# A change to a kernel

A Trainium2 kernel in Tile. Each change is traced through the code before it is run; then its result is given, and at the end why.

## The inputs

From the reference program:

~~~python
D_MODEL = 1024
BATCH = 1
SEQ = 512
DEPTH = 2
HEAD_DIM = 64
Q_BLOCK = 128
SCALE = HEAD_DIM ** -0.5
A_HEADS = 4
B_HEADS = 6
C_HEADS = 6
D_PAIRS = ((128, 1), (512, 4), (2048, 16))
D_GROUPS = len(D_PAIRS)
D_HEADS_PER_GROUP = 2
D_HEADS = D_GROUPS * D_HEADS_PER_GROUP
N_BRANCH = 4
FFN_HIDDEN = 2816
REL_BUCKETS = 32
REL_MAX_DIST = 128
REL_HEADS = A_HEADS + D_HEADS
RMS_EPS = 1e-6
NEG_INF = -1e30
IN_SPLITS = (
    A_HEADS * 2 * HEAD_DIM, A_HEADS * 2 * HEAD_DIM, A_HEADS * 2 * HEAD_DIM,
    B_HEADS * HEAD_DIM, B_HEADS * HEAD_DIM, B_HEADS * HEAD_DIM,
    C_HEADS * HEAD_DIM, C_HEADS * HEAD_DIM, C_HEADS * HEAD_DIM, C_HEADS,
    D_HEADS * HEAD_DIM, D_HEADS * HEAD_DIM, D_HEADS * HEAD_DIM,
    N_BRANCH * D_MODEL,
)
D_IN = sum(IN_SPLITS)
BRANCH_WIDTHS = (A_HEADS * 2 * HEAD_DIM, B_HEADS * HEAD_DIM, C_HEADS * HEAD_DIM, D_HEADS_PER_GROUP * HEAD_DIM)
kernel_name = 'hybrid_gated_parallel_mixers'
_drawn_inputs = setup_inputs
def setup_inputs(seed: int = 0) -> dict:
    key = jax.random.key(seed)
    ks = iter(jax.random.split(key, 32))
    L, D = DEPTH, D_MODEL
    def nrm(shape, scale):
        return jax.random.normal(next(ks), shape, jnp.float32) * scale
    def gain(shape):
        return 1.0 + nrm(shape, 0.02)
    return {
        'x': nrm((BATCH, SEQ, D), 1.0),
        'rel_table': nrm((REL_BUCKETS, REL_HEADS), 0.2),
        'ffn1_norm': gain((L, D)),
        'ffn1_w_in': nrm((L, D, 2 * FFN_HIDDEN), D ** -0.5),
        'ffn1_w_out': nrm((L, FFN_HIDDEN, D), FFN_HIDDEN ** -0.5),
        'mix_norm': gain((L, D)),
        'w_in': nrm((L, D, D_IN), D ** -0.5),
        'gate_bias': nrm((L, N_BRANCH * D), 0.02),
        'forget_bias': 2.0 + nrm((L, C_HEADS), 0.1),
        'a_q_norm': gain((L, HEAD_DIM)),
        'a_k_norm': gain((L, HEAD_DIM)),
        'a_lambda': nrm((L, 4, HEAD_DIM), 0.1),
        'a_subln': gain((L, 2 * HEAD_DIM)),
        'c_q_norm': gain((L, HEAD_DIM)),
        'c_k_norm': gain((L, HEAD_DIM)),
        'd_q_norm': gain((L, HEAD_DIM)),
        'd_k_norm': gain((L, HEAD_DIM)),
        'w_branch': jnp.concatenate([nrm((L, w, D), w ** -0.5) for w in BRANCH_WIDTHS], axis=1),
        'w_out': nrm((L, D, D), D ** -0.5),
        'ffn2_norm': gain((L, D)),
        'ffn2_w_in': nrm((L, D, 2 * FFN_HIDDEN), D ** -0.5),
        'ffn2_w_out': nrm((L, FFN_HIDDEN, D), FFN_HIDDEN ** -0.5),
    }
def setup_inputs(seed=0):
    import zlib
    import numpy as np
    out = dict(_drawn_inputs(seed))
    spreads = {}
    factors = {'ffn1_norm': 4.053,
     'gate_bias': 8.0,
     'forget_bias': 32.288,
     'a_q_norm': 5.078,
     'a_k_norm': 4.835,
     'a_subln': 16.699,
     'c_q_norm': 8.0,
     'c_k_norm': 8.0,
     'd_q_norm': 8.0,
     'd_k_norm': 8.0,
     'ffn2_norm': 5.795}
    for name, (base, spread) in spreads.items():
        noise = np.random.default_rng([zlib.crc32(name.encode()), seed]).standard_normal(out[name].shape)
        drawn = base * np.exp(spread * noise) if base else spread * noise
        out[name] = __import__('jax').numpy.asarray(drawn.astype(out[name].dtype))
    for name, factor in factors.items():
        out[name] = (out[name] * factor).astype(out[name].dtype)
    return out
~~~

## The kernel

This version passes the check below. Parts that the changes do not touch are left out, as marked.

~~~python
import math
from contextlib import ExitStack
import numpy as np
import concourse.bass as bass
import concourse.tile as tile
from concourse import mybir
from concourse._compat import with_exitstack
from concourse.masks import make_identity
F32 = mybir.dt.float32
F32R = mybir.dt.float32r
BF16 = mybir.dt.bfloat16
AF = mybir.ActivationFunctionType
ALU = mybir.AluOpType
AX = mybir.AxisListType
PSUM = bass.MemoryType.PSUM
DRAM = bass.MemoryType.DRAM
P = 128
D = 1024
S = 512
L = 2
HID = 2816
NK = D // P
NH = HID // P
# ... lines 24 to 29 stand in the diff
OFF = dict(aq=0, ak=512, av=1024, bq=1536, bk=1920, bv=2304, cq=2688, ck=3072, cv=3456,
           dq=3846, dk=4230, dv=4614, gl=4998)
BR_ROW = (0, 512, 896, 1280)
BR_K = (4, 3, 3, 1)
TOK_N = dict(a0=384, a1=384, a2=384, a3=384, bv=384, c0=390, c1=384, c2=384, d0=384, d1=384, d2=384)
UNITS = 2
D_PAIRS = ((128, 1), (512, 4), (2048, 16))
PV = dict(n1=0, nm=8, n2=16, gb=24, aq=56, ak=57, cq=58, ck=59, dq=60, dk=61, sub=62)
NPV = 63
D_W = (256, 128, 128)
D_L = (384, 256, 256)
A_L = 640
# ... lines 42 to 56 left out
    oh = [_one_hot(A_L, 511 - u, 511 - u >= 0)]
# ... lines 58 to 65 left out
    sel = np.zeros((2, P), np.float32)
# ... lines 67 to 70 left out
def trunk_kernel(ctx: ExitStack, tc: tile.TileContext, a, out):
    nc = tc.nc
    cst = ctx.enter_context(tc.tile_pool(name="cst", bufs=1))
    per = ctx.enter_context(tc.tile_pool(name="per", bufs=1))
    wp = ctx.enter_context(tc.tile_pool(name="wp", bufs=4))
    drm = ctx.enter_context(tc.tile_pool(name="drm", bufs=1, space=DRAM))
    psm = ctx.enter_context(tc.tile_pool(name="psm", bufs=4, space=PSUM))
    psa = ctx.enter_context(tc.tile_pool(name="psa", bufs=2, space=PSUM))
    V = nc.vector
    A = nc.scalar
    T = nc.tensor
    ident = cst.tile([P, P], F32, name="ident")
# ... lines 83 to 87 left out
    onec = cst.tile([P, 1], F32, name="onec")
# ... lines 89 to 93 left out
    maskb = cst.tile([P, 2, P], BF16, name="maskb")
    sel = cst.tile([2, P], F32, name="sel")
    pv = cst.tile([P, L, NPV], F32, name="pv")
    fb = cst.tile([P, L, 6], F32, name="fb")
    lamc = cst.tile([P, L], F32, name="lamc")
    skew = {}
    def mm_tile(name):
        return psm.tile([P, S], F32, tag="mm", name=name)
    def s_tile(name):
        return psa.tile([P, S], F32, tag="s", name=name)
    def t_tile(name):
        return psa.tile([P, S], F32, tag="t", name=name)
    def load_split(src, n, name):
        raw = wp.tile([P, CW], F32, tag="raw", name=f"raw{name}", bufs=3)
        nc.sync.dma_start(raw[:, :n], src)
        hi = wp.tile([P, CW], F32R, tag="hi", name=f"hi{name}")
        lo = wp.tile([P, CW], F32R, tag="lo", name=f"lo{name}")
        with tc.high_priority(offset=HP):
# ... lines 112 to 126 left out
    class Norm:
# ... lines 128 to 139 left out
            xh = per.tile([P, S], F32R, tag="xh", name=f"xh{self.name}_{m}", bufs=NK)
            xl = per.tile([P, S], F32R, tag="xl", name=f"xl{self.name}_{m}", bufs=NK)
# ... lines 142 to 145 left out
        def finish(self, cols=False):
# ... lines 147 to 151 left out
            if cols:
# ... lines 153 to 158 left out
                sq = A.activation(self.rc, pc[:, :2 * NT], AF.Sqrt, bias=epsc, scale=1.0 / D)
# ... lines 160 to 166 left out
    def perm_view(x, order):
        return x if order == 0 else x.rearrange("p (j r) -> p r j", r=4)
    def perm_src(x, order):
        return x if order == 0 else x.rearrange("p (r j) -> p r j", r=4)
    def mm3(ps, hi, lo, c, xh, xl, first, last):
        wh = hi[:, c * P:(c + 1) * P]
        wl = lo[:, c * P:(c + 1) * P]
# ... lines 174 to 180 stand in the diff
            hi, lo = load_split(src[:, k0 * P:(k0 + n) * P], n * P, f"{name}_{k0}")
# ... lines 182 to 191 stand in the diff
                chain(pu, w_in[l, j, 1], nrm.xh, nrm.xl, f"u{name}{j}")
                g = fp.tile([P, S], F32, tag="g", name=f"g{name}{j}")
                u = fp.tile([P, S], F32, tag="u", name=f"u{name}{j}")
                V.tensor_tensor(g, pg, nrm.rb, ALU.mult)
                A.activation(g, g, AF.Silu)
                V.tensor_tensor(u, pu, nrm.rb, ALU.mult)
                V.tensor_tensor(u, u, g, ALU.mult)
# ... lines 199 to 204 left out
            for m in range(NK):
                po = mm_tile(f"po{name}{m}")
# ... lines 207 to 211 left out
                    nxt.add(m, x[m], lambda n: fp.tile([P, S], F32, tag="sq", name=n, bufs=2))
    def setup(l0x):
        with tc.tile_pool(name="setup", bufs=2) as sp:
# ... lines 215 to 227 left out
            ls = sp.tile([P, L, 2], F32, name="ls")
            V.tensor_reduce(ls, lp, AX.X, ALU.add)
            A.activation(ls, ls, AF.Exp)
            for l in range(L):
                lam_init = 0.8 - 0.6 * math.exp(-0.3 * l)
                V.tensor_tensor(lamc[:, l:l + 1], ls[:, l, 0:1], ls[:, l, 1:2], ALU.subtract)
                V.tensor_scalar(lamc[:, l:l + 1], lamc[:, l:l + 1], lam_init, None, ALU.add)
                c = PV["sub"]
                V.tensor_scalar(pv[:, l, c:c + 1], pv[:, l, c:c + 1], 1.0 - lam_init, None, ALU.mult)
    def setup_bias():
        with tc.tile_pool(name="setupb", bufs=2) as sp:
            tab = sp.tile([33, 10], F32, name="tab")
# ... lines 240 to 246 stand in the diff
            for g in range(3):
                for h in range(2):
                    jobs.append((AH + 2 * g + h, o, D_L[g], D_W[g], ("d", g, h)))
                o += D_L[g]
            for i, (h, o, ln, w, key) in enumerate(jobs):
                st = sp.tile([33, P], F32, tag="st", name=f"st{i}")
                V.tensor_copy(st, tab[:, h:h + 1].to_broadcast([33, P]))
                row = sp.tile([P, A_L], F32, tag="row", name=f"row{i}")
# ... lines 255 to 263 left out
    def mixer(l, x, nrm, nxt, xs):
        with tc.tile_pool(name=f"mx{l}", bufs=1, reuse_waits="tile") as mp:
            def sb_tile(name):
                return mp.tile([P, S], F32, tag="sb", name=name, bufs=6)
            def st_tile(name, dt=F32R):
                return mp.tile([P, S], dt, tag="st", name=name, bufs=10)
            def bias_tile(name, srcs):
                t = mp.tile([P, S], F32, tag="bias", name=f"bias{l}{name}", bufs=4)
# ... lines 272 to 281 stand in the diff
                        xh = tok_sel(nrm.xh[k], order, t)
                        xl = tok_sel(nrm.xl[k], order, t)
# ... lines 284 to 300 stand in the diff
                        src = ps[t][:, c + 64 * hh:c + 64 * hh + 64]
                        h = dst[:, t, 192 * hh:192 * hh + 64]
                        lo = dst[:, t, 64 + 64 * hh:128 + 64 * hh]
                        A.activation(h, src, AF.Copy, scale=rcol(0, t))
                        V.scalar_tensor_tensor(lo, src, rcol(0, t), h.bitcast(F32), ALU.mult, ALU.subtract)
            def v_tile(name):
                return mp.tile([P, NT, 256], F32R, tag="v", name=f"v{l}{name}", bufs=4)
            def head_norm(tiles, name):
                nh = 4
                n = nh * NT
                ss = mp.tile([P, n], F32, tag="ss", name=f"ss{l}{name}", bufs=2)
                for i, tl in enumerate(tiles):
                    sq = sb_tile(f"hs{l}{name}{i}")
# ... lines 314 to 320 left out
            def feat_psum(tiles, c0, name):
                pt = t_tile(f"pf{l}{name}")
                for t in range(NT):
                    T.transpose(pt[:, t * P:(t + 1) * P], tiles[t][:, c0:c0 + P], ident)
                return pt
# ... lines 326 to 336 left out
            def stack_q(src, gain, name):
                q = [st_tile(f"q{l}{name}{hh}") for hh in range(2)]
                for hh in range(2):
                    r0, r1 = 64 * hh, 64 - 64 * hh
                    hi_of(q[hh][r0:r0 + 64], src, r0, gain)
                    lo_of(q[hh][r1:r1 + 64], src, r0, gain, q[hh][r0:r0 + 64])
                return q
            def stack_k(src, gain, name):
                k = [st_tile(f"k{l}{name}{hh}") for hh in range(2)]
                kl = st_tile(f"kl{l}{name}")
                for hh in range(2):
                    r0, r1 = 64 * hh, 64 - 64 * hh
                    h = k[hh][r0:r0 + 64]
                    hi_of(h, src, r0, gain)
                    lo_of(kl[r0:r0 + 64], src, r0, gain, h)
                    V.tensor_copy(k[hh][r1:r1 + 64], h.bitcast(F32))
                return k + [kl]
            def scores(qs, ks, hh, i, name, mask=None):
                ps = s_tile(f"s{l}{name}")
                n = max(256, (i + 1) * P)
                r0 = 64 * hh
                b = slice(i * P, (i + 1) * P)
                T.matmul(ps[:, :n], qs[hh][:, b], ks[hh][:, :n], start=True, stop=False)
                T.matmul(ps[:, :n], qs[hh][r0:r0 + 64, b], ks[2][r0:r0 + 64, :n], start=False, stop=mask is None)
# ... lines 361 to 388 stand in the diff
                nm = mp.tile([P, 1], F32, tag="nm", name=f"nm{l}{name}", bufs=4)
                V.tensor_scalar(nm, mx, -1.0, None, ALU.mult)
                A.activation(e[:, :w], e[:, :w], AF.Exp, bias=nm, accum_out=lsum)
                return e
            def transposed(e, nb, name):
                pt = t_tile(f"ptr{l}{name}")
# ... lines 395 to 397 left out
            def probs_t(e, nb, name):
                pt = transposed(e, nb, name)
                r = mp.tile([P, 4, 256], F32, tag="ph", name=f"pT{l}{name}", bufs=2)
                r = r.rearrange("p a b -> p (a b)")
                A.activation(r[:, :nb * P], pt, AF.Copy)
                return r
            class Weighted:
                def __init__(self, o, v, hh, name):
                    self.o, self.v, self.hh, self.name = o, v, hh, name
                def row(self, e, i):
                    c = (i % 2) * P
                    nm = f"{self.name}{i}"
                    if c == 0:
                        self.h = mp.tile([P, 4, 256], F32R, tag="ph", name=f"ph{l}{nm}", bufs=2)
                        self.lo = mp.tile([P, 4, 256], F32R, tag="pl", name=f"pl{l}{nm}", bufs=2)
                        nc.gpsimd.memset(self.h[:, i + 1, 0:P].bitcast(F32), 0.0)
                        nc.gpsimd.memset(self.lo[:, i + 1, 0:P].bitcast(F32), 0.0)
                    pt = transposed(e, i + 1, nm).rearrange("p (b q) -> p b q", q=P)
# ... lines 416 to 423 stand in the diff
                        w = self.v[:, b, 128 * self.hh:128 * self.hh + 128]
                        T.matmul(po[:, :256], w, self.h[:, b, :], start=b == 0, stop=False)
                        T.matmul(po[:, :256], w, self.lo[:, b, :], start=False, stop=b == i)
                    r0, r1 = 64 * self.hh, 64 - 64 * self.hh
                    t = mp.tile([P, 256], F32, tag="oc", name=f"oc{l}{self.name}{i}", bufs=1)
                    A.activation(t[r0:r0 + 64], po[r1:r1 + 64, :256], AF.Copy)
                    V.tensor_tensor(self.o[r0:r0 + 64, (i - 1) * P:(i + 1) * P], po[r0:r0 + 64, :256], t[r0:r0 + 64],
                                    ALU.add)
            def raw_o(name):
                return mp.tile([P, NT, P], F32, tag="oraw", name=f"o{l}{name}", bufs=2)
            def heads_t(o, name):
                pt = t_tile(f"pot{l}{name}")
                for t in range(NT):
                    T.transpose(pt[:, t * P:(t + 1) * P], o[:, t, :], ident)
                return pt
            def o_split(src, name, gain=None):
                h = mp.tile([P, S], F32R, tag="oh", name=f"oh{l}{name}", bufs=7)
                lo = mp.tile([P, S], F32R, tag="ol", name=f"ol{l}{name}", bufs=7)
                if gain is None:
                    A.activation(h, src, AF.Copy)
                    V.tensor_tensor(lo, src, h.bitcast(F32), ALU.subtract)
                else:
                    A.activation(h, src, AF.Copy, scale=gain)
                    V.scalar_tensor_tensor(lo, src, gain, h.bitcast(F32), ALU.mult, ALU.subtract)
# ... lines 448 to 458 stand in the diff
                    V.tensor_tensor(g, pg, nrm.rb, ALU.mult)
                    A.activation(g, g, AF.Exp, bias=pv[:, l, c:c + 1], scale=-1.0)
                    A.activation(g, g, AF.Ln, bias=onec)
                    A.activation(g, g, AF.Exp, scale=-1.0)
                if m % per_chunk == 0:
                    n = per_chunk * kb * P
                    wbr[b] = load_split(a[f"w_br{b}"][l][:, m * kb * P:m * kb * P + n], n, f"br{l}{b}{m}")
                hi, lo = wbr[b]
# ... lines 467 to 472 stand in the diff
                        acc.append(t)
                        V.tensor_tensor(t, po, g, ALU.mult)
                    else:
# ... lines 476 to 491 stand in the diff
                        mx = mp.tile([P, 1], F32, tag="mx", name=f"mxA{l}{h}{i}{m}", bufs=4)
                        es.append(softmax_row(ps, bias[:, S - w:], w, ls[:, m:m + 1], mx, f"A{h}{i}{m}"))
                    V.reciprocal(ls[:, 2:4], ls[:, 0:2])
                    V.tensor_tensor(ls[:, 3:4], ls[:, 3:4], lamc[:, l:l + 1], ALU.mult)
# ... lines 496 to 526 stand in the diff
                            V.scalar_tensor_tensor(q, ps, 0.125, nrm.rb, ALU.mult, ALU.mult)
# ... lines 528 to 570 stand in the diff
                    fc = sb_tile(f"fc{l}")
                    V.tensor_tensor_scan(fc[:6], pf[:6, :], zeroc[:6, :].to_broadcast([6, S]), 0.0, ALU.add, ALU.add)
# ... lines 573 to 642 stand in the diff
                V.tensor_tensor(dm, dm, dls[2], ALU.max)
                for g in range(3):
                    V.tensor_tensor(dls[g], dls[g], dm, ALU.subtract)
                    A.activation(dls[g], dls[g], AF.Exp)
                V.tensor_tensor(dm, dls[0], dls[1], ALU.add)
                V.tensor_tensor(dm, dm, dls[2], ALU.add)
# ... lines 649 to 674 stand in the diff
                    h = mp.tile([P, S], F32R, tag="oh", name=f"mh{l}{m}", bufs=7)
                    lo = mp.tile([P, S], F32R, tag="ol", name=f"ml{l}{m}", bufs=7)
                else:
                    h = mp.tile([P, S], F32R, tag="st", name=f"mh{l}{m}", bufs=10)
                    lo = mp.tile([P, S], F32R, tag="st", name=f"ml{l}{m}", bufs=10)
                A.activation(h, acc[m], AF.Copy)
# ... lines 681 to 684 left out
            for m in range(NK):
                xr = sb_tile(f"xr{l}{m}")
                nc.gpsimd.dma_start(xr, xs[m])
                po = mm_tile(f"pmo{l}{m}")
# ... lines 689 to 696 left out
    nrm = Norm(0, "n1", "f1_0")
    with tc.tile_pool(name="first", bufs=2) as fp:
        for m in range(NK):
            t = per.tile([P, S], F32, tag="x", name=f"x{m}", bufs=NK)
            nc.scalar.dma_start(t, a["x"][m])
            x.append(t)
            nrm.add(m, t, lambda n: fp.tile([P, S], F32, tag="sq", name=n))
# ... lines 704 to 716 stand in the diff
        nrm = nxt
        last = l == L - 1
        nxt = None if last else Norm(l + 1, "n1", f"f1_{l + 1}")
        ffn(l, a["f2_in"], a["f2_out"], x, nrm, nxt, f"b{l}", last)
        if not last:
            nxt.finish()
            nrm = nxt
# ... lines 724 to 742 left out
    r["w_bqk"] = _tiles(w[:, :, OFF["bq"]:OFF["bv"]])
    r["w_gate"] = _tiles(w[:, :, OFF["gl"]:])
# ... lines 745 to 747 left out
    r["w_out"] = _tiles(i["w_out"])
# ... lines 749 to 770 left out
~~~

## The check

Each version is built for the chip and then run in the instruction-level simulator with its race detector on. The run must end, and the outputs must be finite and agree with the reference within bounds. A version can fail by a data race, a semaphore race, a deadlock, NaN or inf, wrong values, a read of memory that it has not written, or a refusal by the build. The simulator fills memory that was never written with NaN and refuses most reads of bytes that still belong to an earlier tile. Tile gives a tile its slot at its first write; tiles of one tag take their slots in the order in which the code first writes them, while other ready work may be reordered; a deadlock over slots is found when the kernel is built. The race detector takes semaphore waits and drains, with what follows from them, as order. Queue order serves between TensorE's matmuls and transposes, except in the row-tile case below; on another engine it does not order a compute instruction's write after an earlier compute instruction's read, whatever the distance. It also counts as data races, when nothing orders them, two engines on one PSUM bank and 32-partition quadrant, reads included; two matmuls from different row tiles of one tiling mode into one bank and quadrant; and two Pool instructions in which different Q7 cores both read or both write the same 16 partitions, the cores being counted from each operand's start partition. A wait on an engine's compute instruction covers its earlier compute instructions. Most reads of SBUF or PSUM bytes last written under another tensor's name are refused, padding included.

## Change 1, to the kernel above

~~~diff
--- before.py
+++ after.py
@@ -24,6 +24,8 @@
 NT = S // P
 EPS = 1e-6
 HP = 3000
+LAG1 = 1
+LAG2 = 1
 NEG = -1e30
 AH = 4
 CW = 512
@@ -174,7 +176,7 @@
         T.matmul(ps, wh, xh, start=first, stop=False)
         T.matmul(ps, wh, xl, start=False, stop=False)
         T.matmul(ps, wl, xh, start=False, stop=last)
-    def chain(ps, src, xh, xl, name):
+    def chain_steps(ps, src, xh, xl, name):
         nk = len(xh)
         for k0 in range(0, nk, 4):
             n = min(4, nk - k0)
@@ -182,10 +184,16 @@
             for c in range(n):
                 k = k0 + c
                 mm3(ps, hi, lo, c, xh[k], xl[k], k == 0, k == nk - 1)
-    def ffn(l, w_in, w_out, x, nrm, nxt, name, final):
+                yield 0.65
+    def chain(*args):
+        for _ in chain_steps(*args):
+            pass
+    def ffn(l, w_in, w_out, x, nrm, nxt, name, final, hook=None):
         with tc.tile_pool(name=f"ff{name}", bufs=2, reuse_waits="tile") as fp:
             fh, fl = [], []
             for j in range(NH):
+                if j == 2 and hook is not None:
+                    hook()
                 pg = mm_tile(f"pg{name}{j}")
                 chain(pg, w_in[l, j, 0], nrm.xh, nrm.xl, f"g{name}{j}")
                 pu = mm_tile(f"pu{name}{j}")
@@ -240,7 +248,7 @@
             V.memset(tab, 1.0)
             nc.gpsimd.dma_start(tab[0:32, :], a["rel_table"])
             ohl = A_L + sum(D_L)
-            oh = sp.tile([33, ohl], F32, name="oh")
+            oh = sp.tile([33, ohl], F32, name="oh", bufs=1)
             nc.gpsimd.dma_start(oh, a["oh"])
             jobs = [(h, 0, A_L, S, ("a", h)) for h in range(AH)]
             o = A_L
@@ -272,10 +280,10 @@
                 for c, src in srcs:
                     nc.gpsimd.dma_start(t[:, c:c + src.shape[-1]], src)
                 return t
-            def proj_tok(grp, order):
+            def proj_tok(grp, order, ps):
                 n = TOK_N[grp]
                 src = a["w_tok_" + grp]
-                ps = [mm_tile(f"pt{l}{grp}{t}") for t in range(NT)]
+                ps.extend(mm_tile(f"pt{l}{grp}{t}") for t in range(NT))
                 for k in range(NK):
                     hi, lo = load_split(src[l, k], n, f"t{l}{grp}{k}")
                     for t in range(NT):
@@ -284,17 +292,23 @@
                         T.matmul(ps[t][:, :n], xh, hi[:, :n], start=k == 0, stop=False)
                         T.matmul(ps[t][:, :n], xh, lo[:, :n], start=False, stop=False)
                         T.matmul(ps[t][:, :n], xl, hi[:, :n], start=False, stop=k == NK - 1)
-                return ps
+                        yield 0.49
             def rcol(order, t):
                 return nrm.rc[:, order * NT + t:order * NT + t + 1]
-            def evac_f32(ps, n, grp, order):
+            def evac_qk(ps, grp, order):
                 res = []
                 for t in range(NT):
-                    v = mp.tile([P, 384], F32, tag="q1", name=f"q1{l}{grp}{t}", bufs=8)
+                    v = mp.tile([P, 256], F32, tag="q1", name=f"q1{l}{grp}{t}", bufs=8)
                     with tc.high_priority(offset=HP):
-                        A.activation(v[:, :n], ps[t][:, :n], AF.Copy, scale=rcol(order, t))
+                        A.activation(v, ps[t][:, :256], AF.Copy, scale=rcol(order, t))
                     res.append(v)
                 return res
+            def evac_v32(ps, grp, order):
+                v = mp.tile([P, NT, P], F32, tag="v", name=f"v{l}{grp}", bufs=4)
+                with tc.high_priority(offset=HP):
+                    for t in range(NT):
+                        A.activation(v[:, t, :], ps[t][:, 256:384], AF.Copy, scale=rcol(order, t))
+                return v
             def evac_v(ps, t, c, dst):
                 with tc.high_priority(offset=HP):
                     for hh in range(2):
@@ -361,28 +375,34 @@
                 if mask is not None:
                     T.matmul(ps[:, b], identb, mask, start=False, stop=True)
                 return ps[:, :(i + 1) * P]
-            def proj_norm(grp, order, mix, v=None):
-                ps = proj_tok(grp, order)
-                tl = evac_f32(ps, 384 if v is None else 256, grp, order)
-                if v is not None:
+            def proj_norm(key, grp, order, mix, extra=()):
+                ps = []
+                yield from proj_tok(grp, order, ps)
+                tl = evac_qk(ps, grp, order)
+                if mix == "c":
+                    v = v_tile(grp)
                     for t in range(NT):
                         evac_v(ps, t, 256, v)
+                    if grp == "c0":
+                        forget(ps)
+                else:
+                    v = evac_v32(ps, grp, order)
                 head_norm(tl, grp)
                 gq = pv[:, l, PV[mix + "q"]:PV[mix + "q"] + 1]
                 gk = pv[:, l, PV[mix + "k"]:PV[mix + "k"] + 1]
-                pq = feat_psum(tl, 0, grp + "q")
-                if mix == "d":
-                    q = st_tile(f"qD{l}{grp}", F32)
-                    V.tensor_scalar(q, pq, gq, None, ALU.mult)
-                else:
-                    q = stack_q(pq, gq, grp)
-                pk = feat_psum(tl, P, grp + "k")
-                if mix == "d":
-                    k = st_tile(f"kD{l}{grp}", F32)
-                    V.tensor_scalar(k, pk, gk, None, ALU.mult)
-                else:
-                    k = stack_k(pk, gk, grp)
-                return q, k, tl, ps
+                res = [None, None, v]
+                def feat(j):
+                    g = (gq, gk)[j]
+                    pt = feat_psum(tl, j * P, f"{grp}{j}")
+                    if mix == "d":
+                        res[j] = st_tile(f"D{l}{grp}{j}", F32)
+                        V.tensor_scalar(res[j], pt, g, None, ALU.mult)
+                    else:
+                        res[j] = (stack_q, stack_k)[j](pt, g, grp)
+                    if j == 1:
+                        ready[key] = tuple(res)
+                at(1, lambda: feat(0))
+                at(2, lambda: feat(1))
             def softmax_row(ps, bias, w, lsum, mx, name):
                 e = sb_tile(f"e{l}{name}")
                 V.tensor_tensor_reduce(e[:, :w], ps, bias, 1.0, -3.0e38, ALU.add, ALU.max, accum_out=mx)
@@ -416,8 +436,6 @@
                     h = self.h[:, :i + 1, c:c + P]
                     A.activation(h, pt, AF.Copy)
                     V.tensor_tensor(self.lo[:, :i + 1, c:c + P], pt, h.bitcast(F32), ALU.subtract)
-                    if c:
-                        self.flush(i)
                 def flush(self, i):
                     po = t_tile(f"po{l}{self.name}{i}")
                     for b in range(i + 1):
@@ -448,11 +466,12 @@
                 return h, lo
             acc = []
             wbr = {}
-            def unit(b, m, o):
+            def unit(b, m):
+                o = outs[b]
                 kb = BR_K[b]
                 per_chunk = 4 // kb
                 pg = mm_tile(f"pgl{l}{b}{m}")
-                chain(pg, a["w_gate"][l, b * NK + m], nrm.xh, nrm.xl, f"gl{l}{b}{m}")
+                yield from chain_steps(pg, a["w_gate"][l, b * NK + m], nrm.xh, nrm.xl, f"gl{l}{b}{m}")
                 g = mp.tile([P, S], F32, tag="g", name=f"gt{l}{b}{m}", bufs=3)
                 c = PV["gb"] + b * NK + m
                 with tc.high_priority(offset=HP):
@@ -467,6 +486,7 @@
                 po = mm_tile(f"pbr{l}{b}{m}")
                 for k in reversed(range(kb)):
                     mm3(po, hi, lo, (m % per_chunk) * kb + k, o[k][0], o[k][1], k == kb - 1, k == 0)
+                    yield 0.65
                 with tc.high_priority(offset=HP):
                     if b == 0:
                         t = per.tile([P, S], F32, tag="x", name=f"acc{l}{m}", bufs=NK)
@@ -476,16 +496,23 @@
                         V.tensor_tensor(g, po, g, ALU.mult)
                         V.tensor_tensor(acc[m], acc[m], g, ALU.add)
             outs = [[], [], [], []]
-            pend = []
+            ready = {}
+            later = {}
+            now = [0]
+            def at(delta, fn):
+                later.setdefault(now[0] + delta, []).append(fn)
             def proj_a(h):
                 bias = bias_tile(f"A{h}", [(0, skew["a", h])])
-                return proj_norm(f"a{h}", 0, "a")[:3] + (bias,)
-            def attn_a(h, st):
-                q, k, va, bias = st
+                yield from proj_norm(("a", h), f"a{h}", 0, "a")
+                biases["a", h] = bias
+            biases = {}
+            def rows_a(h):
+                q, k, va = ready["a", h]
+                bias = biases["a", h]
                 o = raw_o(f"A{h}")
-                for i in range(NT):
+                def row(i):
                     w = (i + 1) * P
-                    ls = mp.tile([P, 4], F32, tag="ls", name=f"lsA{l}{h}{i}", bufs=4)
+                    ls = mp.tile([P, 4], F32, tag="ls", name=f"lsA{l}{h}{i}", bufs=6)
                     es = []
                     for m in range(2):
                         ps = scores(q, k, m, i, f"A{h}{i}{m}")
@@ -496,31 +523,41 @@
                     V.tensor_scalar(es[1][:, :w], es[1][:, :w], ls[:, 3:4], None, ALU.mult)
                     V.scalar_tensor_tensor(es[0][:, :w], es[0][:, :w], ls[:, 2:3], es[1][:, :w],
                                            ALU.mult, ALU.subtract)
-                    pT = probs_t(es[0], i + 1, f"A{h}{i}")
-                    po = t_tile(f"poA{l}{h}{i}")
-                    for b in range(i + 1):
-                        T.matmul(po[:, :P], pT[:, b * P:(b + 1) * P], va[b][:, 256:384], start=b == 0, stop=b == i)
-                    A.activation(o[:, i, :], po[:, :P], AF.Copy)
-                sq = sb_tile(f"sqA{l}{h}")
-                sq3 = sq.rearrange("p (t d) -> p t d", d=P)
-                A.activation(sq3, o, AF.Square)
-                ss = mp.tile([P, 16], F32, tag="ss", name=f"ssA{l}{h}", bufs=2)
-                V.tensor_reduce(ss[:, :4], sq3, AX.X, ALU.add)
-                y = rsq_small(ss[:, :4], 4, 1.0 / P, mp, f"A{l}{h}")
-                V.tensor_tensor(o, o, y[:, :4].unsqueeze(2).to_broadcast([P, NT, P]), ALU.mult)
-                outs[0].append(o_split(heads_t(o, f"A{h}"), f"A{h}", pv[:, l, PV["sub"]:PV["sub"] + 1]))
+                    def trans():
+                        pT = probs_t(es[0], i + 1, f"A{h}{i}")
+                        at(LAG2, lambda: av(pT))
+                    def av(pT):
+                        po = t_tile(f"poA{l}{h}{i}")
+                        for b in range(i + 1):
+                            T.matmul(po[:, :P], pT[:, b * P:(b + 1) * P], va[:, b, :], start=b == 0, stop=b == i)
+                        A.activation(o[:, i, :], po[:, :P], AF.Copy)
+                        if i == NT - 1:
+                            norm()
+                    at(LAG1, trans)
+                def norm():
+                    sq = sb_tile(f"sqA{l}{h}")
+                    sq3 = sq.rearrange("p (t d) -> p t d", d=P)
+                    A.activation(sq3, o, AF.Square)
+                    ss = mp.tile([P, 16], F32, tag="ss", name=f"ssA{l}{h}", bufs=2)
+                    V.tensor_reduce(ss[:, :4], sq3, AX.X, ALU.add)
+                    y = rsq_small(ss[:, :4], 4, 1.0 / P, mp, f"A{l}{h}")
+                    V.tensor_tensor(o, o, y[:, :4].unsqueeze(2).to_broadcast([P, NT, P]), ALU.mult)
+                    at(1, lambda: outs[0].append(
+                        o_split(heads_t(o, f"A{h}"), f"A{h}", pv[:, l, PV["sub"]:PV["sub"] + 1])))
+                return [lambda i=i: row(i) for i in range(NT)]
             vb = []
+            def proj_bv():
+                ps = []
+                yield from proj_tok("bv", 0, ps)
+                vb.extend(v_tile(f"B{j}") for j in range(3))
+                for t in range(NT):
+                    for j in range(3):
+                        evac_v(ps, t, P * j, vb[j])
             def proj_b(f):
-                if f == 0:
-                    ps = proj_tok("bv", 0)
-                    vb.extend(v_tile(f"B{j}") for j in range(3))
-                    for t in range(NT):
-                        for j in range(3):
-                            evac_v(ps, t, P * j, vb[j])
                 res = []
                 for j, c in enumerate((f, 3 + f)):
                     ps = mm_tile(f"pqB{l}{f}{j}")
-                    chain(ps, a["w_bqk"][l, c], nrm.xh, nrm.xl, f"bqk{l}{c}")
+                    yield from chain_steps(ps, a["w_bqk"][l, c], nrm.xh, nrm.xl, f"bqk{l}{c}")
                     q = sb_tile(f"qkB{l}{c}")
                     with tc.high_priority(offset=HP):
                         if j == 0:
@@ -528,43 +565,53 @@
                         else:
                             V.tensor_tensor(q, ps, nrm.rb, ALU.mult)
                     res.append((stack_k if j else stack_q)(q, None, f"B{f}"))
-                return res
-            def attn_b(f, st):
-                q, k = st
+                at(2, lambda: ready.__setitem__(("b", f), res))
+            def pair_rows(o, v, name, out, score):
+                wv = [Weighted(o, v, hh, f"{name}{hh}") for hh in range(2)]
+                def row(i, hh):
+                    e = score(i, hh)
+                    def trans():
+                        wv[hh].row(e, i)
+                        if i % 2:
+                            at(LAG2, av)
+                    def av():
+                        wv[hh].flush(i)
+                        if hh == 1 and i == NT - 1:
+                            out.append(o_split(o, name))
+                    at(LAG1, trans)
+                return [lambda i=i, hh=hh: row(i, hh) for i in range(NT) for hh in range(2)]
+            def rows_b(f):
+                q, k = ready["b", f]
                 o = raw_o(f"B{f}").rearrange("p t d -> p (t d)")
-                wv = [Weighted(o, vb[f], hh, f"B{f}{hh}") for hh in range(2)]
-                for i in range(NT):
+                def score(i, hh):
                     w = (i + 1) * P
-                    for hh in range(2):
-                        nm = f"B{f}{i}{hh}"
-                        ps = scores(q, k, hh, i, nm, maskb[:, 0, :])
-                        e = sb_tile(f"e{l}{nm}")
-                        r = sb_tile(f"r{l}{nm}")
-                        A.activation(e[:, :w], ps, AF.Abs)
-                        A.activation(e[:, :w], e[:, :w], AF.Exp, scale=-1.0)
-                        A.activation(e[:, :w], e[:, :w], AF.Ln, bias=onec)
-                        V.tensor_scalar(r[:, :w], ps, 0.0, None, ALU.max)
-                        V.tensor_tensor_scan(r[:, :w][:, ::-1], e[:, :w][:, ::-1], r[:, :w][:, ::-1], 0.0,
-                                             ALU.add, ALU.add)
-                        V.tensor_tensor(e[:, :w], ps, r[:, :w], ALU.subtract)
-                        A.activation(e[:, :w], e[:, :w], AF.Exp)
-                        wv[hh].row(e, i)
-                outs[1].append(o_split(o, f"B{f}"))
+                    nm = f"B{f}{i}{hh}"
+                    ps = scores(q, k, hh, i, nm, maskb[:, 0, :])
+                    e = sb_tile(f"e{l}{nm}")
+                    r = sb_tile(f"r{l}{nm}")
+                    A.activation(e[:, :w], ps, AF.Abs)
+                    A.activation(e[:, :w], e[:, :w], AF.Exp, scale=-1.0)
+                    A.activation(e[:, :w], e[:, :w], AF.Ln, bias=onec)
+                    V.tensor_scalar(r[:, :w], ps, 0.0, None, ALU.max)
+                    V.tensor_tensor_scan(r[:, :w][:, ::-1], e[:, :w][:, ::-1], r[:, :w][:, ::-1], 0.0,
+                                         ALU.add, ALU.add)
+                    V.tensor_tensor(e[:, :w], ps, r[:, :w], ALU.subtract)
+                    A.activation(e[:, :w], e[:, :w], AF.Exp)
+                    return e
+                return pair_rows(o, vb[f], f"B{f}", outs[1], score)
             fcd = []
-            def proj_c(f):
-                v = v_tile(f"C{f}")
-                q, k, _, ps = proj_norm(f"c{f}", 0, "c", v)
-                if f == 0:
-                    fu = mp.tile([P, NT, 6], F32, tag="fu", name=f"fu{l}")
-                    fr = mp.tile([P, NT, 6], F32, tag="fr", name=f"fr{l}")
-                    for t in range(NT):
-                        V.scalar_tensor_tensor(fu[:, t, :], ps[t][:, 384:390], rcol(0, t), fb[:, l, :],
-                                               ALU.mult, ALU.add)
-                    A.activation(fr, fu, AF.Relu, scale=-1.0)
-                    A.activation(fu, fu, AF.Abs)
-                    A.activation(fu, fu, AF.Exp, scale=-1.0)
-                    A.activation(fu, fu, AF.Ln, bias=onec)
-                    V.tensor_tensor(fu, fu, fr, ALU.add)
+            def forget(ps):
+                fu = mp.tile([P, NT, 6], F32, tag="fu", name=f"fu{l}")
+                fr = mp.tile([P, NT, 6], F32, tag="fr", name=f"fr{l}")
+                for t in range(NT):
+                    V.scalar_tensor_tensor(fu[:, t, :], ps[t][:, 384:390], rcol(0, t), fb[:, l, :],
+                                           ALU.mult, ALU.add)
+                A.activation(fr, fu, AF.Relu, scale=-1.0)
+                A.activation(fu, fu, AF.Abs)
+                A.activation(fu, fu, AF.Exp, scale=-1.0)
+                A.activation(fu, fu, AF.Ln, bias=onec)
+                V.tensor_tensor(fu, fu, fr, ALU.add)
+                def cum():
                     pf = t_tile(f"pfl{l}")
                     for t in range(NT):
                         T.transpose(pf[:6, t * P:(t + 1) * P], fu[:, t, :], ident)
@@ -573,70 +620,78 @@
                     fd = drm.tile([6, S], F32, name=f"fcd{l}")
                     nc.gpsimd.dma_start(fd, fc[:6])
                     fcd.append(fd)
+                at(1, cum)
+            def rows_c(f):
+                q, k, v = ready["c", f]
+                o = raw_o(f"C{f}").rearrange("p t d -> p (t d)")
                 ngc = [bias_tile(f"C{f}{hh}", [(0, fcd[0][2 * f + hh, :].partition_broadcast(P))]) for hh in range(2)]
-                return q, k, v, ngc
-            def attn_c(f, st):
-                q, k, v, ngc = st
-                o = raw_o(f"C{f}").rearrange("p t d -> p (t d)")
-                wv = [Weighted(o, v, hh, f"C{f}{hh}") for hh in range(2)]
-                for i in range(NT):
+                def score(i, hh):
                     w = (i + 1) * P
-                    for hh in range(2):
-                        nm = f"C{f}{i}{hh}"
-                        ps = scores(q, k, hh, i, nm, maskb[:, 1, :])
-                        ls = mp.tile([P, 4], F32, tag="ls", name=f"ls{l}{nm}", bufs=4)
-                        mx = mp.tile([P, 1], F32, tag="mx", name=f"mx{l}{nm}", bufs=4)
-                        e = softmax_row(ps, ngc[hh][:, :w], w, ls[:, 0:1], mx, nm)
-                        V.reciprocal(ls[:, 1:2], ls[:, 0:1])
-                        V.tensor_scalar(e[:, :w], e[:, :w], ls[:, 1:2], None, ALU.mult)
-                        wv[hh].row(e, i)
-                outs[2].append(o_split(o, f"C{f}"))
+                    nm = f"C{f}{i}{hh}"
+                    ps = scores(q, k, hh, i, nm, maskb[:, 1, :])
+                    ls = mp.tile([P, 4], F32, tag="ls", name=f"ls{l}{nm}", bufs=6)
+                    mx = mp.tile([P, 1], F32, tag="mx", name=f"mx{l}{nm}", bufs=4)
+                    e = softmax_row(ps, ngc[hh][:, :w], w, ls[:, 0:1], mx, nm)
+                    V.reciprocal(ls[:, 1:2], ls[:, 0:1])
+                    V.tensor_scalar(e[:, :w], e[:, :w], ls[:, 1:2], None, ALU.mult)
+                    return e
+                return pair_rows(o, v, f"C{f}", outs[2], score)
             dot, dls = [], []
             def proj_d(g):
-                bias = [bias_tile(f"D{g}{hh}", [(0, skew["d", g, hh])]) for hh in range(2)]
-                return proj_norm(f"d{g}", min(g, 1), "d")[:3] + (bias,)
-            def attn_d(g, st):
-                qd, kd, tl, bias = st
+                biases["d", g] = [bias_tile(f"D{g}{hh}", [(0, skew["d", g, hh])]) for hh in range(2)]
+                yield from proj_norm(("d", g), f"d{g}", min(g, 1), "d")
+            def rows_d(g):
+                qd, kd, v = ready["d", g]
+                bias = biases["d", g]
                 order = min(g, 1)
                 o = raw_o(f"D{g}")
                 ls = mp.tile([P, NT, 2], F32, tag="lsC", name=f"lsD{l}{g}", bufs=2)
                 mxs = mp.tile([P, NT, 2], F32, tag="mxD", name=f"mxD{l}{g}", bufs=2)
-                for i in range(NT):
+                def row(i, hh):
                     b0 = max(0, i - 1) if g == 0 else i
                     nb = i - b0 + 1
                     w = nb * P
-                    for hh in range(2):
-                        r0 = hh * 64
-                        nm = f"D{g}{i}{hh}"
-                        ps = s_tile(f"s{l}{nm}")
-                        T.matmul(ps[:, :w], qd[r0:r0 + 64, i * P:(i + 1) * P], kd[r0:r0 + 64, b0 * P:(i + 1) * P],
-                                 start=True, stop=True)
-                        e = softmax_row(ps[:, :w], bias[hh][:, D_W[g] - w:D_W[g]], w, ls[:, i, hh:hh + 1],
-                                        mxs[:, i, hh:hh + 1], nm)
+                    r0 = hh * 64
+                    nm = f"D{g}{i}{hh}"
+                    ps = s_tile(f"s{l}{nm}")
+                    T.matmul(ps[:, :w], qd[r0:r0 + 64, i * P:(i + 1) * P], kd[r0:r0 + 64, b0 * P:(i + 1) * P],
+                             start=True, stop=True)
+                    e = softmax_row(ps[:, :w], bias[hh][:, D_W[g] - w:D_W[g]], w, ls[:, i, hh:hh + 1],
+                                    mxs[:, i, hh:hh + 1], nm)
+                    def trans():
                         pT = probs_t(e, nb, nm)
+                        at(LAG2, lambda: av(pT))
+                    def av(pT):
                         po = t_tile(f"po{l}{nm}")
                         for b in range(nb):
-                            T.matmul(po[:, :64], pT[:, b * P:(b + 1) * P],
-                                     tl[b0 + b][:, 256 + r0:256 + r0 + 64], start=b == 0, stop=b == nb - 1)
+                            T.matmul(po[:, :64], pT[:, b * P:(b + 1) * P], v[:, b0 + b, r0:r0 + 64],
+                                     start=b == 0, stop=b == nb - 1)
                         A.activation(o[:, i, r0:r0 + 64], po[:, :64], AF.Copy)
-                rl = mp.tile([P, NT, 2], F32, tag="rlD", name=f"rlD{l}{g}", bufs=2)
-                V.reciprocal(rl, ls)
-                o4 = o.rearrange("p t (h d) -> p t h d", d=64)
-                V.tensor_tensor(o4, o4, rl.unsqueeze(3).to_broadcast([P, NT, 2, 64]), ALU.mult)
-                A.activation(ls, ls, AF.Ln)
-                V.tensor_tensor(mxs, mxs, ls, ALU.add)
-                pt = heads_t(o, f"D{g}")
-                od = mp.tile([P, S], F32, tag="v", name=f"dot{l}{g}", bufs=4)
-                V.tensor_copy(perm_view(od, order), perm_src(pt, order))
-                dot.append(od)
-                pl = t_tile(f"pls{l}{g}")
-                for i in range(NT):
-                    T.transpose(pl[:2, i * P:(i + 1) * P], mxs[:, i, :], ident)
-                dl = mp.tile([2, S], F32, tag="row", name=f"dl{l}{g}", bufs=3)
-                V.tensor_copy(perm_view(dl, order), perm_src(pl[:2, :], order))
-                dls.append(dl)
-                if g == 2:
-                    merge_d()
+                        if i == NT - 1 and hh == 1:
+                            close()
+                    at(LAG1, trans)
+                def close():
+                    rl = mp.tile([P, NT, 2], F32, tag="rlD", name=f"rlD{l}{g}", bufs=2)
+                    V.reciprocal(rl, ls)
+                    o4 = o.rearrange("p t (h d) -> p t h d", d=64)
+                    V.tensor_tensor(o4, o4, rl.unsqueeze(3).to_broadcast([P, NT, 2, 64]), ALU.mult)
+                    A.activation(ls, ls, AF.Ln)
+                    V.tensor_tensor(mxs, mxs, ls, ALU.add)
+                    at(1, turn)
+                def turn():
+                    pl = t_tile(f"pls{l}{g}")
+                    for i in range(NT):
+                        T.transpose(pl[:2, i * P:(i + 1) * P], mxs[:, i, :], ident)
+                    dl = mp.tile([2, S], F32, tag="row", name=f"dl{l}{g}", bufs=3)
+                    V.tensor_copy(perm_view(dl, order), perm_src(pl[:2, :], order))
+                    dls.append(dl)
+                    pt = heads_t(o, f"D{g}")
+                    od = mp.tile([P, S], F32, tag="v", name=f"dot{l}{g}", bufs=4)
+                    V.tensor_copy(perm_view(od, order), perm_src(pt, order))
+                    dot.append(od)
+                    if g == 2:
+                        merge_d()
+                return [lambda i=i, hh=hh: row(i, hh) for i in range(NT) for hh in range(2)]
             def merge_d():
                 dm = sb_tile(f"dm{l}")[:2]
                 V.tensor_tensor(dm, dls[0], dls[1], ALU.max)
@@ -649,26 +704,81 @@
                 V.reciprocal(dm, dm)
                 for g in range(3):
                     V.tensor_tensor(dls[g], dls[g], dm, ALU.mult)
-                    pa = t_tile(f"pal{l}{g}")
-                    T.matmul(pa, sel, dls[g], start=True, stop=True)
-                    V.tensor_tensor(dot[g], dot[g], pa, ALU.mult)
+                    ad = drm.tile([2, S], F32, name=f"ad{l}{g}")
+                    nc.gpsimd.dma_start(ad, dls[g])
+                    al = sb_tile(f"al{l}{g}")
+                    for hh in range(2):
+                        nc.gpsimd.dma_start(al[64 * hh:64 * hh + 64], ad[hh, :].partition_broadcast(64))
+                    V.tensor_tensor(dot[g], dot[g], al, ALU.mult)
                 V.tensor_tensor(dot[0], dot[0], dot[1], ALU.add)
                 V.tensor_tensor(dot[0], dot[0], dot[2], ALU.add)
                 outs[3].append(o_split(dot[0], "D"))
-            jobs = ([(0, proj_a, attn_a, h) for h in range(4)] + [(1, proj_b, attn_b, f) for f in range(3)]
-                    + [(2, proj_c, attn_c, f) for f in range(3)] + [(3, proj_d, attn_d, g) for g in range(3)])
-            st = jobs[0][1](jobs[0][3])
-            for j, (b, _, attn, i) in enumerate(jobs):
-                attn(i, st)
-                if len(outs[b]) == BR_K[b]:
-                    pend.extend((b, m, outs[b]) for m in range(NK))
-                if j + 1 < len(jobs):
-                    st = jobs[j + 1][1](jobs[j + 1][3])
-                    for u in pend[:UNITS]:
-                        unit(*u)
-                    del pend[:UNITS]
-            for u in pend:
-                unit(*u)
+            def units(b, m0, m1):
+                return [(b, unit(b, m)) for m in range(m0, m1)]
+            def fill(items, budget):
+                spent = 0.0
+                while items and spent < budget:
+                    b, gen = items[0]
+                    if b is not None and len(outs[b]) < BR_K[b]:
+                        break
+                    cost = next(gen, None)
+                    if cost is None:
+                        items.pop(0)
+                    else:
+                        spent += cost
+                return spent
+            def tick(first, items, budget):
+                now[0] += 1
+                todo = later.pop(now[0], []) + ([first] if first else [])
+                debt = 0.0
+                for j, fn in enumerate(todo):
+                    fn()
+                    share = budget / len(todo)
+                    debt += fill(items, share - debt) - share
+                if not todo:
+                    fill(items, budget)
+            work = []
+            plan = [(("a", h), rows_a) for h in range(4)]
+            plan += [(("b", f), rows_b) for f in range(3)]
+            plan += [(("c", f), rows_c) for f in range(3)]
+            plan += [(("d", g), rows_d) for g in range(3)]
+            p = {("a", h): (None, proj_a(h)) for h in range(4)}
+            p.update({("b", f): (None, proj_b(f)) for f in range(3)})
+            p.update({("c", f): (None, proj_norm(("c", f), f"c{f}", 0, "c")) for f in range(3)})
+            p.update({("d", g): (None, proj_d(g)) for g in range(3)})
+            during = {
+                ("a", 0): [p["a", 2]], ("a", 1): [p["a", 3]], ("a", 2): [(None, proj_bv())],
+                ("a", 3): [p["b", 0]],
+                ("b", 0): [p["b", 1]] + units(0, 0, 2), ("b", 1): [p["b", 2]] + units(0, 2, 5),
+                ("b", 2): [p["c", 0]] + units(0, 5, 8),
+                ("c", 0): [p["c", 1]] + units(1, 0, 2), ("c", 1): [p["c", 2]] + units(1, 2, 5),
+                ("c", 2): [p["d", 0]] + units(1, 5, 8),
+                ("d", 0): [p["d", 1]] + units(2, 0, 2), ("d", 1): [p["d", 2]] + units(2, 2, 5),
+                ("d", 2): units(2, 5, 6),
+            }
+            cost = {"a": 15.7, "b": 10.4, "c": 15.8, "d": 15.7}
+            ucost = (7.8, 7.2, 7.2, 5.9)
+            with tc.manual_schedule(engines={T.engine}):
+                fill([p["a", 0]], 1e9)
+                items = [p["a", 1]]
+                while ("a", 0) not in ready or items:
+                    tick(None, items, 4.0)
+                items = []
+                for key, rows in plan:
+                    while key not in ready:
+                        tick(None, items, 4.0)
+                    rs = rows(key[1])
+                    new = during[key]
+                    total = sum(15.7 if g is None else ucost[g] for g, _ in new)
+                    if key[0] in "ab" and new and new[0][0] is None and key != ("a", 2) and key != ("b", 2) \
+                            and key not in (("a", 0), ("a", 1)):
+                        total -= 5.3
+                    items += new
+                    for r in rs:
+                        tick(r, items, total / len(rs))
+                items += units(2, 6, 8) + units(3, 0, 8)
+                while items or any(t > now[0] for t in later):
+                    tick(None, items, 4.0)
             mh, ml = [], []
             for m in range(NK):
                 if m < 7:
@@ -704,13 +814,11 @@
     nrm.finish()
     for l in range(L):
         nxt = Norm(l, "nm", f"m_{l}")
-        ffn(l, a["f1_in"], a["f1_out"], x, nrm, nxt, f"a{l}", False)
+        ffn(l, a["f1_in"], a["f1_out"], x, nrm, nxt, f"a{l}", False, setup_bias if l == 0 else None)
         nxt.finish(cols=True)
         xs = [drm.tile([P, S], F32, name=f"xs{l}{m}") for m in range(NK)]
         for m in range(NK):
             nc.gpsimd.dma_start(xs[m], x[m])
-        if l == 0:
-            setup_bias()
         nrm, nxt = nxt, Norm(l, "n2", f"f2_{l}")
         x = mixer(l, x, nrm, nxt, xs)
         nxt.finish()
~~~

### Trace

1. Diff in order.
- Constants `LAG1 = 1`, `LAG2 = 1`.
- `chain` becomes the generator `chain_steps`, yielding 0.65 per k.
- `ffn` gets `hook`, run at `j == 2`; `setup_bias` moves there; tile `oh` drops to `bufs=1`.
- `proj_tok` yields 0.49 per (k, t); PSUM tag "mm".
- `evac_f32` splits into `evac_qk` (tag "q1", now 256 wide) and `evac_v32` (tag "v", `bufs=4`).
- `proj_norm` defers its transposes with `at`; tag "st".
- `Weighted.row` loses its call of `flush`.
- `unit` becomes a generator.
- A, B, C and D rows split into score, transpose and value stages at ticks t, t+1, t+2; tags "sb", "ls", "ph", "pl", "t", "s".
- `merge_d` replaces the `sel` matmul by a DRAM round trip.
- A tick scheduler under `tc.manual_schedule(engines={T.engine})` replaces the job loop.
- `setup_bias()` leaves the outer loop.

2. `hook()` in `ffn`: are the skew tiles ready before `bias_tile` reads `skew["a", h]`? The hook runs within the first `ffn` at l = 0, before `mixer(0, ...)`, and the dictionary lives at kernel scope. Earlier than before, so the names exist. The pool "setupb" is now open beside the ffn pool; several tile declarations are left out, so no space total can be formed.

3. `evac_qk`: `v` is [P, 256] and is written whole from `ps[t][:, :256]`. `feat_psum(tl, j * P, ...)` reads columns 0:128 and 128:256. All written, in bounds. Columns 256:384 go to `v[:, t, :]`, and the readers now use `va[:, b, :]` and `v[:, b0 + b, r0:r0 + 64]`: the same data, F32 against F32 `pT`.

4. Tag "q1": 8 slots, 4 per projection. a0 and a1 take 8; a2 takes a0's, whose two `feat` transposes were issued before rows a0 began (`while ("a", 0) not in ready or items`). That closes. Tag "st": 5 per A head, so a0 and a1 fill 10, and a2's `feat(0)` needs a0's. The tick of that call decides, so the budgets need counting.

5. `proj_tok` has 8 × 4 = 32 steps of 0.49. For ("a", 0), `total = 15.7`, four rows, budget 3.925 per tick. `fill` continues while the sum is below the budget: 8 steps give 3.92, still below, so 9 steps (4.41). `debt` carries between the shares of a tick but starts at 0.0 each tick. Ticks 1 to 3 run 27 steps. In tick 4, todo is `trans(2)`, `av(1)`, `row(3)`, share 1.308. The first fill runs 3 steps; the second runs the last 2 (0.98 < 1.147), and the next `next` runs the generator's tail and pops it. So the projection ends in the tick of `row(3)`, just before it. `feat(0)` comes one tick later, after `row(3)`'s score matmuls, so a0's "st" slots are freed by PE work already issued. That closes too. The same count holds for a3 during a1, leaving `items` empty.

6. Tag "v", 4 slots, in order of first write: a0, a1, a2, a3 (during a1), then `vb.extend(v_tile(f"B{j}") for j in range(3))` written by `proj_bv` during a2. When `proj_bv` evacuates, a0 and a1 are finished or finishing; a2 and a3 are still needed. B0 and B1 take the slots of a0 and a1. B2 is the fifth live tile, and needs a2's slot. Who reads a2's `va` last? `av` of row 3, `T.matmul(po[:, :P], pT[...], va[:, b, :], ...)`.

7. Does that `av` precede whatever depends on B2's evacuation in PE order? ("a", 2) again has `total = 15.7` (its key is excluded from the 5.3 deduction) and `items == [proj_bv]`. By step 5's count `proj_bv` ends in tick 4 of a2, in the second fill. Its tail issues, per t, `evac_v(ps, t, P * j, vb[j])` for j = 0, 1, 2. Every one of the four `ps[t]` is read by the j = 2 evacuation, so none of the four PSUM "mm" slots (`bufs=4`) is released until B2 can be written. Then `row(3)` runs and sets `at(1, trans)`.

8. Tick 5 is a3's row 0. a3 is ready: its `feat` calls ran in ticks 1 and 2 of a2. `items += [p["b", 0]]`; total = 15.7 − 5.3 = 10.4, budget 2.6. todo in order: `av(2)` of a2, `trans(3)` of a2, `row(0)` of a3; share 0.867. After `av(2)`, `fill` advances `proj_b(0)`: `ps = mm_tile(...)`, then `chain_steps` runs `mm3` into it. The gate `b is not None` does not hold this item back. That matmul needs an "mm" slot. Only afterwards does `trans(3)` issue and set `av` of row 3 for tick 6.

9. Chain: first `pqB` matmul waits for a release of a `proj_bv` `ps` tile; that waits for the j = 2 `evac_v`; that waits for a2's "v" slot; that waits for `av(3)` of a2. `av(3)` stands later on TensorE than the `pqB` matmul. `tc.manual_schedule(engines={T.engine})` names TensorE; its body is not printed, but its name and the tick code's whole purpose say the written order is kept there. The Trainium skill's TensorE page says MATMULs start and complete in program order, with only LDWEIGHTS pulled ahead, so the hardware offers no way past either. The cycle is closed.

10. Could some slot free it? a3's `va` is live until a3's rows, which start in this tick. B0 and B1 are unread until the B rows. No other "mm" tile exists, since `proj_tok` took all `NT = 4`. `tc.high_priority` on the evacuations only reorders ready work and frees no slot. Evacuating other t first does not help, since each needs j = 2.

11. Remaining places. `merge_d` writes `ad` by DMA, reads it by broadcast into `al[0:64]` and `al[64:128]`, and then multiplies in SBUF: every row is written, and Tile tracks the dependence. `fcd[0]` is filled by `cum` one tick after c0's projection, and `rows_c(0)` waits on ready at two ticks after: ordered. `Weighted.flush(i)` follows both rows of its pair, since its `trans` at i odd schedules it. `lambda i=i, hh=hh` binds the loop values.

12. Weighing: no value error or race was found in the printed changes. The slot cycle on "v" and "mm" follows from fixed counts and arises in every build if TensorE keeps written order; it would surface when the kernel is built. The remaining doubt is the unseen body of the manual schedule and the unformed space total in step 2. Forecast: deadlock over slots.

Verdict before the run: it deadlocks (chance of passing: 14 in 100).

### Result

The version deadlocked.

~~~text
DeadlockException: Deadlock detected!
Tile pl0B002_5122 (needed by I-5124, InstMemset from kernel.py::434) is waiting for a slot of tag 'pl' of pool 'mx0' (bufs=2); all of that tag's slots are held by pl0B000_4902, pl0B010_4953.
Tile v0B2_4495 (needed by I-4504, InstActivation from kernel.py::318) is waiting for a slot of tag 'v' of pool 'mx0' (bufs=4); all of that tag's slots are held by v0B0_4493, v0B1_4494, v0a2_3759, v0a3_4131.
Tile pqB000_4573 (needed by I-4580, InstMatmult from kernel.py::176) is waiting for a slot of tag 'mm' of pool 'psm' (bufs=4); all of that tag's slots are held by pt0bv0_4192, pt0bv1_4193, pt0bv2_4194, pt0bv3_4195.
Tile hibqk01_0_4876 (needed by I-4878, InstActivation from kernel.py::114) is waiting for a slot of tag 'hi' of pool 'wp' (bufs=4); all of that tag's slots are held by hibqk00_0_4576, hibqk00_4_4645, hibqk03_0_4708, hibqk03_4_4761.
Tile rawbqk04_4_4966 (needed by I-4967, InstDMACopy from kernel.py::110) is waiting for a slot of tag 'raw' of pool 'wp' (bufs=3); all of that tag's slots are held by rawbqk01_0_4874, rawbqk01_4_4892, rawbqk04_0_4940.
If the tiles on a line above must be live at the same time, raise bufs= for their tag or give some of them another tag.
  line 874, in kernel: with tile.TileContext(nc) as tc:
~~~

## Trying a fix

Steps 6 to 9 found this fault: v0B2_4495 waits behind v0a2_3759, and pqB000_4573 behind the four pt0bv tiles. A repair must end `proj_bv` after a2's last `av`. Moving it into a3 ahead of `p["b", 0]` does so without a fifth slot.

~~~diff
--- before.py
+++ after.py
@@ -748,6 +748,6 @@
             p.update({("d", g): (None, proj_d(g)) for g in range(3)})
             during = {
-                ("a", 0): [p["a", 2]], ("a", 1): [p["a", 3]], ("a", 2): [(None, proj_bv())],
-                ("a", 3): [p["b", 0]],
+                ("a", 0): [p["a", 2]], ("a", 1): [p["a", 3]], ("a", 2): [],
+                ("a", 3): [(None, proj_bv()), p["b", 0]],
                 ("b", 0): [p["b", 1]] + units(0, 0, 2), ("b", 1): [p["b", 2]] + units(0, 2, 5),
                 ("b", 2): [p["c", 0]] + units(0, 5, 8),
~~~

In a3 the total is 31.4 - 5.3 = 26.1, so a tick has 6.525. `proj_bv` ends in the third tick, while a2's last `av` opens the second. B0, B1 and B2 then take the slots of a0, a1 and a2, and C0 later takes a3's. No tile grows. The "st", "ph" and "pl" orders also close on paper; a fault that the first hid, a space total or a race remains the risk. Chance of passing: 77 in 100.

The patched version passed the check.

The run confirms that the printed orders of slots close; the patched version was not run on a chip. The patch cures the fault for the check, but a2's four row ticks now have no projection to fill them, so that overlap is given up. "A repair must end `proj_bv` after a2's last `av`" is too strong: a fifth slot or a separate tag could also break the cycle. No other place to mend shows.

## Why change 1 failed

The rule is the settled one: a tile waits at its first write until a slot of its tag is free, and an engine kept in written order cannot pass that wait to reach the reader that would free the slot. That TensorE is so kept under `manual_schedule(engines={T.engine})` is read from the name, and both runs agree with it.

Before the change the A values sat in "q1", and `proj_tok("bv", 0)` ran after `attn_a(3)`, so these two waits could not meet.

On a chip. The build stops while the instructions are being ordered, so no program exists and nothing reaches a chip.

The trace in hindsight. The forecast was right, for the right cause; steps 6 to 9 decided it. Step 5 has one false order: "todo is `trans(2)`, `av(1)`, `row(3)`"; the list is `av(1)`, `trans(2)`, `row(3)`, because tick 3 runs `trans(1)` before `row(2)`. The counts stand: 27 steps in three ticks, then 3 and 2. In a2 of the failing version the first three ticks hold four entries each, still 9 steps apiece, so step 7 holds. Step 9 rested on the unprinted body of the manual schedule; the results bear out kept order. The space total left open in step 2 did not stop the patched version, which changes no tile's size or slot count.

To carry over. When a rewrite interleaves stages on an engine kept in written order and moves tiles to a shared tag, list the live holders of that tag at each evacuation, and check that the reader freeing the next slot is written before any instruction of that engine that waits, directly or through other engines, on the evacuation; here that is the matmul needing the PSUM slots the evacuation holds.
